# FFN gate/up eviction under deferred normalisation: the rstd row multiply moves from Pool (on the gate) to Vector (on the up product), with PSUM release semaphores renamed to match

A Trainium2 kernel in raw Bass, reviewed for correctness before it was run.

## The reference

~~~python
import math
import jax, jax.numpy as jnp
from jax import lax
import numpy as np
D_MODEL = 1024
BATCH = 1
SEQ = 1024
DEPTH = 2
S5_WIDTH = 256
S5_GROUP = 16
S5_GROUPS = S5_WIDTH // S5_GROUP
S5_STATE = 64
S5_DT_MIN = 0.001
S5_DT_MAX = 0.1
DSA_HEADS = 8
DSA_HEAD_DIM = 64
DSA_WIDTH = DSA_HEADS * DSA_HEAD_DIM
DSA_KV_DIM = 64
IDX_HEADS = 4
IDX_DIM = 64
DSA_TOPK_MAX = 256
Q_BLOCK = 128
RET_HEADS = 4
RET_HEAD_DIM = 64
RET_WIDTH = RET_HEADS * RET_HEAD_DIM
RET_CHUNK = 128
ROPE_BASE = 10000.0
REL_BUCKETS = 32
REL_MAX_DIST = 128
D_FF = ((8 * D_MODEL // 3 + 255) // 256) * 256
MIX_WIDTH = S5_WIDTH + DSA_WIDTH + RET_WIDTH
IN_SPLITS = (S5_WIDTH,
             DSA_WIDTH, DSA_KV_DIM, DSA_KV_DIM,
             IDX_HEADS * IDX_DIM, IDX_DIM, IDX_HEADS,
             RET_WIDTH, RET_WIDTH, RET_WIDTH, RET_WIDTH)
IN_WIDTH = sum(IN_SPLITS)
RMS_EPS = 1e-6
GN_EPS = 1e-6
NEG_INF = -1e30
kernel_name = "hybrid_s5_dsa_retention_trunk"
def rmsnorm(x, g):
    xf = x.astype(jnp.float32)
    y = xf * lax.rsqrt(jnp.mean(xf * xf, axis=-1, keepdims=True) + RMS_EPS)
    return (y * g.astype(jnp.float32)).astype(x.dtype)
def t5_bucket(dist):
    n = jnp.maximum(dist, 0)
    max_exact = REL_BUCKETS // 2
    nf = jnp.maximum(n, 1).astype(jnp.float32)
    large = max_exact + (jnp.log(nf / max_exact) / math.log(REL_MAX_DIST / max_exact)
                         * (REL_BUCKETS - max_exact)).astype(jnp.int32)
    large = jnp.minimum(large, REL_BUCKETS - 1)
    return jnp.where(n < max_exact, n, large)
def rotary(x, pos):
    half = x.shape[-1] // 2
    inv = ROPE_BASE ** (-jnp.arange(half, dtype=jnp.float32) / half)
    ang = pos.astype(jnp.float32)[:, None] * inv[None, :]
    cos = jnp.cos(ang)[None, :, None, :]
    sin = jnp.sin(ang)[None, :, None, :]
    x1, x2 = x[..., :half], x[..., half:]
    return jnp.concatenate([x1 * cos - x2 * sin, x2 * cos + x1 * sin], axis=-1)
def s5_mixer(u, a_re, a_im, log_dt, b_re, b_im, c_re, c_im, d_skip, glu_w, glu_b):
    bsz, seq, _ = u.shape
    f32 = jnp.float32
    uf = u.astype(f32).reshape(bsz, seq, S5_GROUPS, S5_GROUP)
    ar, ai = a_re.astype(f32), a_im.astype(f32)
    dt = jnp.exp(log_dt.astype(f32))[:, None]
    mag = jnp.exp(ar * dt)
    ang = ai * dt
    abr, abi = mag * jnp.cos(ang), mag * jnp.sin(ang)
    den = ar * ar + ai * ai
    nr, ni = abr - 1.0, abi
    cr = (nr * ar + ni * ai) / den
    ci = (ni * ar - nr * ai) / den
    br, bi = b_re.astype(f32), b_im.astype(f32)
    bbr = cr[..., None] * br - ci[..., None] * bi
    bbi = cr[..., None] * bi + ci[..., None] * br
    xr = jnp.einsum('blgp,gnp->blgn', uf, bbr)
    xi = jnp.einsum('blgp,gnp->blgn', uf, bbi)
    a_r = jnp.broadcast_to(abr, (1, seq, S5_GROUPS, S5_STATE))
    a_i = jnp.broadcast_to(abi, (1, seq, S5_GROUPS, S5_STATE))
    def combine(e1, e2):
        a1r, a1i, b1r, b1i = e1
        a2r, a2i, b2r, b2i = e2
        return (a2r * a1r - a2i * a1i,
                a2r * a1i + a2i * a1r,
                a2r * b1r - a2i * b1i + b2r,
                a2r * b1i + a2i * b1r + b2i)
    _, _, hr, hi = lax.associative_scan(combine, (a_r, a_i, xr, xi), axis=1)
    y = (jnp.einsum('blgn,gpn->blgp', hr, c_re.astype(f32))
         - jnp.einsum('blgn,gpn->blgp', hi, c_im.astype(f32))
         + d_skip.astype(f32)[None, None] * uf)
    y = jax.nn.gelu(y.reshape(bsz, seq, S5_WIDTH))
    y = y * jax.nn.sigmoid(y @ glu_w.astype(f32) + glu_b.astype(f32))
    return y.astype(u.dtype)
def dsa_attention(q, k, v, q_idx, k_idx, w_idx, rel_bias):
    f32 = jnp.float32
    bsz, seq = q.shape[0], q.shape[1]
    k_sel = min(DSA_TOPK_MAX, seq // 4)
    n_blk = seq // Q_BLOCK
    def to_blocks(a):
        return jnp.swapaxes(a.reshape((bsz, n_blk, Q_BLOCK) + a.shape[2:]), 0, 1)
    kidx = k_idx.astype(f32)
    key_pos = jnp.arange(seq, dtype=jnp.int32)
    scale = DSA_HEAD_DIM ** -0.5
    def block(args):
        qb, qib, wb, start = args
        q_pos = start + jnp.arange(Q_BLOCK, dtype=jnp.int32)
        dots = jnp.einsum('bqhd,bsd->bqhs', qib.astype(f32), kidx) * (IDX_DIM ** -0.5)
        score = jnp.einsum('bqhs,bqh->bqs', jax.nn.relu(dots), wb.astype(f32)) * (IDX_HEADS ** -0.5)
        causal = key_pos[None, None, :] <= q_pos[None, :, None]
        score = jnp.where(causal, score, NEG_INF)
        _, sel = lax.top_k(score, k_sel)
        flat = sel.reshape(bsz, Q_BLOCK * k_sel, 1)
        kg = jnp.take_along_axis(k, flat, axis=1).reshape(bsz, Q_BLOCK, k_sel, DSA_KV_DIM)
        vg = jnp.take_along_axis(v, flat, axis=1).reshape(bsz, Q_BLOCK, k_sel, DSA_KV_DIM)
        dist = q_pos[None, :, None] - sel
        bias = jnp.moveaxis(rel_bias[t5_bucket(dist)], -1, 2)
        logits = (jnp.einsum('bqhd,bqkd->bqhk', qb, kg).astype(f32) * scale
                  + bias.astype(f32))
        logits = jnp.where((dist >= 0)[:, :, None, :], logits, NEG_INF)
        p = jax.nn.softmax(logits, axis=-1).astype(v.dtype)
        return jnp.einsum('bqhk,bqkd->bqhd', p, vg)
    starts = jnp.arange(n_blk, dtype=jnp.int32) * Q_BLOCK
    out = lax.map(block, (to_blocks(q), to_blocks(q_idx), to_blocks(w_idx), starts))
    return jnp.swapaxes(out, 0, 1).reshape(bsz, seq, DSA_WIDTH)
def retention(q, k, v, g, gn_w):
    f32 = jnp.float32
    bsz, seq, _ = q.shape
    nc = seq // RET_CHUNK
    pos = jnp.arange(seq, dtype=jnp.int32)
    shp = (bsz, seq, RET_HEADS, RET_HEAD_DIM)
    qf = rotary(q.astype(f32).reshape(shp), pos)
    kf = rotary(k.astype(f32).reshape(shp), pos) * (RET_HEAD_DIM ** -0.5)
    vf = v.astype(f32).reshape(shp)
    cshp = (bsz, nc, RET_CHUNK, RET_HEADS, RET_HEAD_DIM)
    qc, kc, vc = qf.reshape(cshp), kf.reshape(cshp), vf.reshape(cshp)
    gamma = 1.0 - 2.0 ** (-5.0 - jnp.arange(RET_HEADS, dtype=f32))
    log_g = jnp.log(gamma)
    i = jnp.arange(RET_CHUNK, dtype=f32)
    diff = i[:, None] - i[None, :]
    decay = jnp.where(diff >= 0, jnp.exp(log_g[:, None, None] * jnp.maximum(diff, 0.0)), 0.0)
    qk = jnp.einsum('bnihd,bnjhd->bnhij', qc, kc) * decay[None, None]
    inner = jnp.einsum('bnhij,bnjhd->bnihd', qk, vc)
    wk = jnp.exp(log_g[:, None] * (RET_CHUNK - 1.0 - i)[None, :])
    kv = jnp.einsum('bnjhd,hj,bnjhe->bnhde', kc, wk, vc)
    g_chunk = jnp.exp(log_g * RET_CHUNK)[None, :, None, None]
    def step(state, kv_n):
        return g_chunk * state + kv_n, state
    init = jnp.zeros((bsz, RET_HEADS, RET_HEAD_DIM, RET_HEAD_DIM), f32)
    _, prev = lax.scan(step, init, jnp.swapaxes(kv, 0, 1))
    prev = jnp.swapaxes(prev, 0, 1)
    wq = jnp.exp(log_g[:, None] * (i + 1.0)[None, :])
    cross = jnp.einsum('bnihd,bnhde->bnihe', qc, prev) * wq.T[None, None, :, :, None]
    o = (inner + cross).reshape(shp)
    mu = jnp.mean(o, axis=-1, keepdims=True)
    var = jnp.mean(jnp.square(o - mu), axis=-1, keepdims=True)
    o = ((o - mu) * lax.rsqrt(var + GN_EPS)).reshape(bsz, seq, RET_WIDTH) * gn_w.astype(f32)
    return (jax.nn.silu(g.astype(f32)) * o).astype(q.dtype)
def setup_inputs(seed: int = 0) -> dict:
    key = jax.random.key(seed)
    ks = jax.random.split(key, 24)
    f32 = jnp.float32
    nrm = lambda k, s: jax.random.normal(k, s, f32)
    G, N, P = S5_GROUPS, S5_STATE, S5_GROUP
    lo, hi = math.log(S5_DT_MIN), math.log(S5_DT_MAX)
    return {
        "x": nrm(ks[0], (BATCH, SEQ, D_MODEL)),
        "w_in": nrm(ks[1], (DEPTH, D_MODEL, IN_WIDTH)) * D_MODEL ** -0.5,
        "w_out": nrm(ks[2], (DEPTH, MIX_WIDTH, D_MODEL)) * MIX_WIDTH ** -0.5,
        "norm_mix": 1.0 + 0.02 * nrm(ks[3], (DEPTH, D_MODEL)),
        "ssm_a_re": -0.5 + 0.01 * nrm(ks[4], (DEPTH, G, N)),
        "ssm_a_im": math.pi * jnp.arange(N, dtype=f32)[None, None, :] + 0.01 * nrm(ks[5], (DEPTH, G, N)),
        "ssm_log_dt": lo + (hi - lo) * jax.random.uniform(ks[6], (DEPTH, G), f32),
        "ssm_b_re": nrm(ks[7], (DEPTH, G, N, P)) * (2.0 * P) ** -0.5,
        "ssm_b_im": nrm(ks[8], (DEPTH, G, N, P)) * (2.0 * P) ** -0.5,
        "ssm_c_re": nrm(ks[9], (DEPTH, G, P, N)) * (2.0 * N) ** -0.5,
        "ssm_c_im": nrm(ks[10], (DEPTH, G, P, N)) * (2.0 * N) ** -0.5,
        "ssm_d": nrm(ks[11], (DEPTH, G, P)),
        "ssm_glu_w": nrm(ks[12], (DEPTH, S5_WIDTH, S5_WIDTH)) * S5_WIDTH ** -0.5,
        "ssm_glu_b": 0.01 * nrm(ks[13], (DEPTH, S5_WIDTH)),
        "rel_bias": 0.5 * nrm(ks[14], (REL_BUCKETS, DSA_HEADS)),
        "ret_gn": 1.0 + 0.02 * nrm(ks[15], (DEPTH, RET_WIDTH)),
        "norm_ffn": 1.0 + 0.02 * nrm(ks[16], (DEPTH, D_MODEL)),
        "w_ffn_in": nrm(ks[17], (DEPTH, D_MODEL, 2 * D_FF)) * D_MODEL ** -0.5,
        "w_ffn_out": nrm(ks[18], (DEPTH, D_FF, D_MODEL)) * D_FF ** -0.5,
        "norm_final": 1.0 + 0.02 * nrm(ks[19], (D_MODEL,)),
    }
def reference(x, w_in, w_out, norm_mix, ssm_a_re, ssm_a_im, ssm_log_dt, ssm_b_re, ssm_b_im,
              ssm_c_re, ssm_c_im, ssm_d, ssm_glu_w, ssm_glu_b, rel_bias, ret_gn,
              norm_ffn, w_ffn_in, w_ffn_out, norm_final):
    bsz, seq, _ = x.shape
    split_pts = [int(s) for s in np.cumsum(IN_SPLITS)[:-1]]
    for l in range(DEPTH):
        h = rmsnorm(x, norm_mix[l])
        proj = h @ w_in[l]
        (u, dq, dk, dv, iq, ik, iw, rq, rk, rv, rg) = jnp.split(proj, split_pts, axis=-1)
        y_a = s5_mixer(u, ssm_a_re[l], ssm_a_im[l], ssm_log_dt[l], ssm_b_re[l], ssm_b_im[l],
                       ssm_c_re[l], ssm_c_im[l], ssm_d[l], ssm_glu_w[l], ssm_glu_b[l])
        y_b = dsa_attention(dq.reshape(bsz, seq, DSA_HEADS, DSA_HEAD_DIM), dk, dv,
                            iq.reshape(bsz, seq, IDX_HEADS, IDX_DIM), ik, iw, rel_bias)
        y_c = retention(rq, rk, rv, rg, ret_gn[l])
        mix = jnp.concatenate([y_a, y_b.astype(x.dtype), y_c], axis=-1)
        x = x + mix @ w_out[l]
        h = rmsnorm(x, norm_ffn[l])
        gate, up = jnp.split(h @ w_ffn_in[l], 2, axis=-1)
        x = x + (jax.nn.silu(gate) * up) @ w_ffn_out[l]
    return rmsnorm(x, norm_final)
_drawn_inputs = setup_inputs
def setup_inputs(seed=0):
    import zlib
    import numpy as np
    out = dict(_drawn_inputs(seed))
    spreads = {}
    factors = {'ssm_a_re': 64.0,
     'ssm_a_im': 24.32,
     'ssm_log_dt': 200.0,
     'ssm_b_re': 32.616,
     'ssm_b_im': 33.512,
     'ssm_c_re': 32.768,
     'ssm_c_im': 33.16,
     'ssm_glu_b': 64.0,
     'ret_gn': 5.481,
     'norm_final': 22.936,
     'norm_ffn': 3.91}
    for name, (base, spread) in spreads.items():
        noise = np.random.default_rng([zlib.crc32(name.encode()), seed]).standard_normal(out[name].shape)
        drawn = base * np.exp(spread * noise) if base else spread * noise
        out[name] = __import__('jax').numpy.asarray(drawn.astype(out[name].dtype))
    for name, factor in factors.items():
        out[name] = (out[name] * factor).astype(out[name].dtype)
    return out
~~~

## The kernel before

This version passed the check below.

Parts that the change does not touch are left out, as marked.

~~~python
from contextlib import ExitStack
import numpy as np
import concourse.bass as bass
from concourse import mybir
ALU = mybir.AluOpType
ACTF = mybir.ActivationFunctionType
F32 = mybir.dt.float32
F32R = mybir.dt.float32r
AX_X = mybir.AxisListType.X
ds = bass.ds
P = 128
T, D, DEPTH = 1024, 1024, 2
HALF = 512
KT = D // P
TT = HALF // P
NB = T // P
D_FF = 2816
FF_CHUNKS = (4, 6, 6, 6)
TOPK = 256
ROUNDS = TOPK // 8
HEADS, DH = 8, 64
PAIRS = HEADS // 2
IDX_HEADS = 4
RH = 4
BUCKETS = 32
EPS = 1e-6
NONCAUSAL = -1e38
TAKEN = -3e38
MASKED = -1e31
S5_STEPS = 8
NK = [P * (b + 1) for b in range(NB)]
C_Q, C_K, C_V, C_IQ, C_IK, C_IW, C_RET = 256, 768, 832, 896, 1152, 1216, 1220
U_VK, U_II, U_IQ, U_RET, U_Q, N_PROJ = 2, 3, 4, 6, 14, 18
N_OUT = 8
FFN = []
# ... lines 36 to 43 left out
LAST_CHUNK = len(FF_CHUNKS) - 1
FFN_AT = [sum(FF_CHUNKS[:c]) for c in range(len(FF_CHUNKS))]
UNITS = 4 * (N_PROJ + N_OUT + len(FFN))
GROUPS = {"A": (0, 1), "B": (1, 1), "C": (2, 2), "D": (4, 2), "E": (6, 1), "F": (7, 1),
          "C0": (2, 1), "C1": (3, 1), "D0": (4, 1), "D1": (5, 1)}
RET_BANKS = "ABEF"
# ... lines 50 to 87 left out
def plan():
    counter = [0]
    def window(kind, l, h):
        n = {"proj": N_PROJ, "mixout": N_OUT, "ffn": len(FFN)}[kind]
        u = counter[0]
# ... lines 93 to 163 left out
PLAN = plan()
GEMMS = {"proj": N_PROJ, "mixout": N_OUT, "ffn": len(FFN)}
UNIT = [step[:4] for step in PLAN if step[0] in GEMMS and step[3] < GEMMS[step[0]]]
def unit_bank(kind, i):
    return "AB"[i % 2]
def unit_width(u):
    kind, _, _, i = UNIT[u]
    return P * FF_CHUNKS[FFN[i][1]] if kind == "ffn" and FFN[i][0] == "down" else 1024
def deferred(kind, l, h):
    return (kind, l, h) == ("proj", 1, 1) or kind == "ffn" and (l, h) != (0, 1)
def mix_order(l):
# ... lines 175 to 178 left out
LOADED = []
# ... lines 180 to 228 left out
def build_trunk(nc, x, w_in, w_out, norm_mix, a_re, a_im, log_dt, b_re, b_im, c_re, c_im, ssm_d, glu_w,
                glu_b, rel_bias, ret_gn, norm_ffn, w_ffn_in, w_ffn_out, norm_final, const, out, at):
    ctx = ExitStack()
    with ctx:
        def sb(name, shape, dt=F32, where=None):
            return (where or ctx).enter_context(nc.sbuf_tensor(name, shape, dt))
# ... lines 235 to 288 left out
        Z = part(area, 0, (2, 8, 4, 32), "p (c m q e) -> p c m q e", c=2, m=8, q=4)
# ... lines 290 to 322 left out
                self.prob = where[:, 0:heads * n].rearrange("p (r c) -> p r c", r=heads)
                self.probT = where[:, heads * n:2 * heads * n].rearrange("p (r c) -> p r c", r=heads)
                where, a = (area, 0) if self.first else (scratch, 4 * n)
                b = a + (heads - 1) * n
                self.masks = where[:, a:b].rearrange("p (r c) -> p r c", c=n)
                self.spread = where[:, b:b + 512]
                self.near = where[:, b + 512:b + 768]
                self.banks = ("C0", "C1", "D0", "D1") if self.first else ("C", "D")
            def mask(self, b, n, first=0, last=None):
                last = NK[b] if last is None else last
                if n:
                    return self.masks[:, n - 1, first:last]
                return (score[b] if b >= 2 else self.near)[:, first:last]
        attention = {(l, h): Attention(l, h) for l in range(DEPTH) for h in range(2)}
        psum = ctx.enter_context(nc.psum_tensor("psum", [P, 4096], F32))
        x_dram = nc.dram_tensor("x_half", [2, P, KT * HALF], F32).ap()
        bias_dram = nc.dram_tensor("bias_rows", [HEADS, 384], F32).ap()
        def bank(group, a=0, b=None):
            first, n = GROUPS[group]
            return psum[:, first * 512 + a:first * 512 + (n * 512 if b is None else b)]
        def mix_source(h, k):
            cols = slice(h * HALF, (h + 1) * HALF)
            return uy[:, k, cols] if k < 2 else ao[:, k - 2, :] if k < 6 else ret_o[:, k - 6, :]
        def fill_tmp(where, k):
            return tmp[:, k % 4, :] if where == "tmp" else scratch[:, (k % 4) * HALF:(k % 4 + 1) * HALF]
        def w_lo(u, n=1024):
            return low[:, u % 3, 0:n]
        names = ["ident_loaded", "gains_loaded", "gains_turned", "gains_ready", "const_loaded", "rel_loaded", "params_loaded", "s5_loaded", "raw_loaded0", "raw_loaded1",
                 "raw_loaded2", "hi_ready", "weights_ready", "unit_done", "boot_turned", "boot_dve", "boot_act",
                 "tok_ready", "mean_ready", "rstd_ready", "diag_ready", "spread_ready", "norm_tmp", "h_hi_ready",
                 "h_lo_pool", "h_lo_dve", "k_out", "ik_out", "k_doubled", "ik_doubled", "square_ready", "ssq_added", "sums_ready", "row_ready", "tile_read", "gated", "gate_scaled", "proj_out", "rin_act",
                 "rin_dve", "vw_turned", "vw_ready", "bias_full", "brow_ready", "bias_stored", "bias_loaded",
                 "dt_ready", "angle_ready", "trig_ready", "sc_turned", "sct_ready", "dots_c", "dots_d",
                 "relu_ready", "score_added", "mask_ready", "mask0_ready", "mask1_ready", "logits_c", "logits_d",
                 "nmax_ready", "p_ready", "turned_c", "turned_d", "ptc_ready", "ptd_ready", "values_ready",
                 "rinv_ready", "rows_full", "rbc_ready", "mat_ready", "rot_ready", "rq_turned", "rk_turned",
                 "rq_ready", "rk_ready", "qs_ready", "qk_full", "inner_ready", "o_full", "o_out", "kv_full",
                 "state_ready", "silu_ready", "gvar_ready", "gstd_ready", "ret_out", "ro_turned", "ret_ready",
                 "z_ready", "v_turned_c", "v_turned_d", "vt_c", "vt_d", "k_full", "kt_ready", "v_full", "ht_c",
                 "ht_ready", "hprev_ready", "y_full", "y_ready", "glu_c", "glu_d", "sig_ready", "y_gated",
                 "gate_ready", "atmp_ready", "a_hi_ready", "a_lo_ready", "x_added", "x1_stored", "x_out0",
                 "x_out1", "x_in0", "x_in1", "xa_loaded", "q_moved", "final_loaded", "final_turned", "final_out",
                 "out_stored0", "out_stored1", "out_stored2", "act_chain", "dve_chain", "pool_chain",
                 "round_step"] + [f"xtok_loaded{t}" for t in range(NB)]
        sems = {n: ctx.enter_context(nc.semaphore(n)) for n in names}
        block = ctx.enter_context(nc.Block())
        rows = w_in.rearrange("l (k p) c -> l p k c", p=P)
        rows_out = w_out.rearrange("l (k p) c -> l p k c", p=P)
        rows_gu = w_ffn_in.rearrange("l (k p) c -> l p k c", p=P)
        rows_down = w_ffn_out.rearrange("l (k p) c -> l p k c", p=P)
        def x_tiles(h, a, b):
            return x_dram[h][:, a * HALF:b * HALF].rearrange("p (k c) -> p k c", c=HALF)
        @block.sync
        def _(eng):
            st = Counts()
            def load(u):
                if u >= UNITS:
                    return
                kind, l, h, i = UNIT[u]
                if u >= 3:
                    eng.wait_ge(sems["unit_done"], u - 2)
                width = 512 if kind == "proj" and U_RET <= i < U_Q else P
                dst = w_raw[:, u % 3, 0:unit_width(u)].rearrange("p (k c) -> p k c", c=width)
                if kind == "mixout":
                    sources = [rows_out[l, :, :, i * P:(i + 1) * P]]
                elif kind == "ffn":
                    what, c, f = FFN[i]
                    o = (FFN_AT[c] + f) * P
                    if what == "gate":
                        sources = [rows_gu[l, :, :, o:o + P]]
                    elif what == "up":
# ... lines 394 to 458 left out
            for step in PLAN:
                what = step[0]
                if what in GEMMS:
# ... lines 462 to 464 left out
                    if kind == "proj" and i in (U_VK + 2, U_II + 2):
                        cols = slice(h * HALF, (h + 1) * HALF)
                        n = 2 * l + h
                        if i == U_VK + 2:
                            eng.wait_ge(sems["k_out"], n + 1)
                            eng.dma_start(kT[0:64, cols], kT[64:128, cols]).then_inc(sems["k_doubled"], 16)
                        else:
                            eng.wait_ge(sems["ik_out"], n + 1)
                            eng.dma_start(ikT[64:128, cols], ikT[0:64, cols]).then_inc(sems["ik_doubled"], 16)
                    if kind == "mixout" and (l, h) == (0, 0) and i == 4:
                        eng.dma_start(qT[:, :, :], q_next).then_inc(sems["q_moved"], 16)
                    if kind == "ffn" and i and FFN[i - 1][0] == "down":
                        st.add("x_added")
                        _, c, m = FFN[i - 1]
                        if c == LAST_CHUNK:
# ... lines 480 to 484 left out
                            if h == 0 and m == KT - 1:
                                if l == 0:
                                    eng.wait_ge(sems["x1_stored"], 16)
                                eng.wait_ge(sems["square_ready"], st.now("square_ready"))
                                for g in range(2):
                                    load_group(g, 1)
# ... lines 491 to 520 left out
                elif step[:2] == ("dma", "swap_x"):
                    eng.wait_ge(sems["h_lo_dve"], st.now("h_lo_dve"))
                    for g in range(2):
                        store_group(g, 1)
# ... lines 525 to 538 left out
        def _(eng):
# ... lines 540 to 553 left out
            def add_square(m):
                n = st.add("square_ready")
                if 0 < m < KT - 1:
                    eng.wait_ge(sems["square_ready"], n)
                    if m > 1:
                        eng.wait_ge(sems["ssq_added"], st.now("ssq_added"))
                    eng.tensor_tensor(ssq[:, :], ssq[:, :], tmp[:, 2 + m % 2, :], ALU.add).then_inc(sems["ssq_added"], 1)
                    st.add("ssq_added")
            def masks(l, h, b, j):
# ... lines 563 to 582 left out
                            sems[f"mask{n % 2}_ready"], 1)
                    return
                if j == 0:
                    eng.tensor_copy(at_.near, score[b][:, far:nk]).then_inc(sems["pool_chain"], 1)
                    for n in range(1, heads):
                        eng.tensor_copy(at_.mask(b, n, 0, far), score[b][:, 0:far])
                    eng.wait_ge(sems["pool_chain"], st.add("pool_chain"))
                for n in range(heads):
                    eng.tensor_tensor(at_.mask(b, n, far, nk), at_.near, bias_win[:, 2 * j + n, ::-1], ALU.add).then_inc(
                        sems[f"mask{n % 2}_ready"], 1)
            for step in PLAN:
                what = step[0]
                if what == "fillnorm":
                    if step[2:4] == (0, 0):
                        weight_lo(0)
                    for k in range(KT):
                        tile_lo(k, fill_tmp(step[4], k))
                elif what == "fillraw" and step[2]:
                    st.add("h_hi_ready", KT)
                elif what == "fillmix":
                    for k in mix_order(step[1]):
                        tile_lo(k, mix_source(step[2], k))
                elif what in GEMMS:
                    kind, l, h, i, u = step
                    if i < GEMMS[kind]:
                        weight_lo(u + 1)
                    if kind == "mixout" and i:
                        add_square(i - 1)
                    if kind == "ffn" and i:
                        did, c, f = FFN[i - 1]
                        if did == "gate" and deferred(kind, l, h):
                            eng.wait_ge(sems["gate_ready"], st.add("gate_ready"))
                            eng.tensor_tensor(gate, gate, row, ALU.mult).then_inc(sems["gate_scaled"], 1)
                        elif did == "gate":
                            st.add("gate_ready")
                        if did == "up":
                            if (l, h, c, f) == (0, 0, 0, 0):
                                eng.wait_ge(sems["q_moved"], 16)
                            eng.wait_ge(sems["a_hi_ready"], st.add("a_hi_ready"))
                            eng.tensor_tensor(a_lo[:, f, :], atmp, a_hi[:, f, :].bitcast(F32), ALU.subtract).then_inc(
                                sems["a_lo_ready"], 1)
                        if did == "down" and c == LAST_CHUNK:
                            add_square(f)
                            if h == 0:
                                tile_lo(f, mix_source(1, f))
                            elif l == 0:
                                st.add("h_hi_ready")
                elif what == "attend":
                    _, l, h, b, j, s = step
                    if s == 0 and j == 0:
                        masks(l, h, b, 0)
                    elif s == 1 and j + step_pairs(l, h) < PAIRS:
                        masks(l, h, b, j + step_pairs(l, h))
        @block.scalar
        def _(eng):
            st = Counts()
            act = eng.activation
            def prep(u):
                if u >= UNITS:
                    return
                n = unit_width(u)
                if u >= 2:
                    eng.wait_ge(sems["unit_done"], u - 1)
                eng.wait_ge(sems[f"raw_loaded{u % 3}"], LOADED[u])
                act(w_hi[:, u % 2, 0:n], w_raw[:, u % 3, 0:n], ACTF.Copy).then_inc(sems["hi_ready"], 1)
            def square(m, tile):
                eng.wait_ge(sems["x_added"], st.now("x_added"))
                if m == 0:
                    if st.now("sums_ready"):
                        eng.wait_ge(sems["sums_ready"], st.now("sums_ready"))
                    act(ssq[:, :], tile, ACTF.Square).then_inc(sems["square_ready"], 1)
                else:
                    if m == 1:
                        eng.wait_ge(sems["h_lo_pool"], st.now("h_lo_pool"))
                        eng.wait_ge(sems["h_lo_dve"], st.now("h_lo_dve"))
                        if st.now("a_lo_ready"):
                            eng.wait_ge(sems["a_lo_ready"], st.now("a_lo_ready"))
                    if m == 2:
                        eng.wait_ge(sems["vw_turned"], st.now("vw_turned"))
                        if st.now("atmp_ready"):
                            eng.wait_ge(sems["atmp_ready"], st.now("atmp_ready"))
                    if m > 2:
                        eng.wait_ge(sems["ssq_added"], st.now("ssq_added") - 1)
                    act(tmp[:, 2 + m % 2, :], tile, ACTF.Square).then_inc(sems["square_ready"], 1)
                    st.add("ssq_added", int(m < KT - 1))
            def tile_hi(k, src):
                act(h_hi[:, k, :], src, ACTF.Copy).then_inc(sems["h_hi_ready"], 1)
            def raw_hi(k, gain):
                act(h_hi[:, k, :], xs[:, k, :], ACTF.Copy, scale=gains[:, gain, k:k + 1]).then_inc(sems["h_hi_ready"], 1)
            def tile_free(k, u=None):
                if k < KT - 1:
                    eng.wait_ge(sems["tile_read"], st.now("tile_read") + k + 1)
                elif u is not None:
                    eng.wait_ge(sems["unit_done"], u)
            def evict_proj(l, h, j, u):
                g = unit_bank("proj", j)
                cols = slice(h * HALF, (h + 1) * HALF)
                if U_RET <= j < U_Q:
                    if j in (U_RET + 3, U_Q - 1):
# ... lines 682 to 687 left out
                        for t in (0, 2):
                            act(r_in[:, t, a:a + 2, :].rearrange("p a c -> p (a c)"), bank(RET_BANKS[t]), ACTF.Copy,
                                scale=scale[t]).then_inc(sems["rin_act"], 1)
                    return
                if deferred("proj", l, h):
                    return
                eng.wait_ge(sems["unit_done"], u)
                if j == U_VK:
                    act(kT[64:128, cols], bank(g)[64:128, :], ACTF.Copy, scale=DH ** -0.5).then_inc(sems["k_out"], 1)
                    act(gate[0:64, :], bank(g)[0:64, :], ACTF.Copy).then_inc(sems["proj_out"], 1)
                elif j == U_II:
                    act(ikT[0:64, cols], bank(g)[0:64, :], ACTF.Copy).then_inc(sems["ik_out"], 1)
                    act(gate[64:128, :], bank(g)[64:128, :], ACTF.Copy).then_inc(sems["proj_out"], 1)
                else:
                    src = bank(g)
# ... lines 703 to 707 left out
                    else:
                        dst = (q_next if (l, h) == (0, 1) else qT)[:, j - U_Q, :]
                    act(dst, src, ACTF.Copy).then_inc(sems["proj_out"], 1)
            def proj(l, h, i, u):
                if i:
# ... lines 713 to 719 left out
            def mixout(l, h, i, u):
                if i < N_OUT:
                    prep(u + 1)
                if i:
                    st.add("x_added")
                    square(i - 1, xs[:, i - 1, :])
            def ffn(l, h, i, u):
                did, c, f = FFN[i - 1] if i else (None, 0, 0)
                later = deferred("ffn", l, h)
                if did == "gate" and not later:
                    eng.wait_ge(sems["unit_done"], u)
                    if st.now("atmp_ready"):
                        eng.wait_ge(sems["atmp_ready"], st.now("atmp_ready"))
                    act(gate, bank(unit_bank("ffn", i - 1)), ACTF.Silu).then_inc(sems["gate_ready"], 1)
                if i < len(FFN):
                    prep(u + 1)
                if did == "gate" and later:
                    eng.wait_ge(sems["gated"], st.add("gated"))
                    if st.now("atmp_ready"):
                        eng.wait_ge(sems["atmp_ready"], st.now("atmp_ready"))
                    act(gate, scaled, ACTF.Silu).then_inc(sems["gate_ready"], 1)
                if did == "up":
                    st.add("a_lo_ready")
                    eng.wait_ge(sems["atmp_ready"], st.add("atmp_ready"))
                    act(a_hi[:, f, :], atmp, ACTF.Copy).then_inc(sems["a_hi_ready"], 1)
                if did == "down":
                    st.add("x_added")
# ... lines 747 to 758 left out
            def boot(t):
                put, done = boot_blocks(t)
                if put is not None:
                    eng.wait_ge(sems[f"xtok_loaded{put}"], 16)
                    if put == TT:
                        eng.wait_ge(sems["diag_ready"], 1)
                        eng.wait_ge(sems["h_lo_pool"], KT // 2)
                        eng.wait_ge(sems["h_lo_dve"], KT // 2)
                    if st.now("tok_ready"):
                        eng.wait_ge(sems["tok_ready"], st.now("tok_ready"))
# ... lines 769 to 854 left out
            def retention(l, h, s):
                if s == 3:
                    if (l, h) == (0, 0):
                        eng.wait_ge(sems["bias_stored"], 16)
                    else:
                        eng.wait_ge(sems["h_lo_pool"], st.now("h_lo_pool"))
                        eng.wait_ge(sems["h_lo_dve"], st.now("h_lo_dve"))
                    eng.wait_ge(sems["rq_turned"], st.add("rq_turned"))
                    act(rqT, bank("C").rearrange("p (a c) -> p a c", a=2), ACTF.Copy).then_inc(sems["rq_ready"], 1)
# ... lines 864 to 887 left out
            for step in PLAN:
# ... lines 889 to 923 left out
                elif what == "spread":
                    st.add("spread_ready")
                    if step[1] == "row":
                        eng.wait_ge(sems["spread_ready"], st.now("spread_ready"))
                        act(row, bank("F"), ACTF.Copy).then_inc(sems["row_ready"], 1)
                elif what == "proj":
                    proj(*step[1:])
# ... lines 931 to 953 left out
        def _(eng):
            st = Counts()
            tt, ts, stt = eng.tensor_tensor, eng.tensor_scalar, eng.scalar_tensor_tensor
            MUL, ADD, SUB, MAX = ALU.mult, ALU.add, ALU.subtract, ALU.max
# ... lines 958 to 963 left out
            def tile_lo(k, src):
                n = st.add("h_hi_ready")
                if k % 2:
                    eng.wait_ge(sems["h_hi_ready"], n)
                    tt(h_lo[:, k, :], src, h_hi[:, k, :].bitcast(F32), SUB).then_inc(sems["h_lo_dve"], 1)
            def boot(t):
                _, done = boot_blocks(t)
# ... lines 971 to 977 left out
            def rstd(which):
# ... lines 979 to 981 left out
                else:
                    eng.wait_ge(sems["sums_ready"], st.add("sums_ready"))
                    link(ts(tok4[:, :], bank("F", 0, TT), 1.0 / D, EPS, MUL, ADD))
                eng.reciprocal(tok4[:, :], tok4[:, :]).then_inc(sems["mean_ready"], 1)
# ... lines 986 to 996 left out
            def fillnorm(src, gain, u, where):
# ... lines 998 to 1009 left out
                if st.now("ssq_added"):
                    eng.wait_ge(sems["ssq_added"], st.now("ssq_added"))
                for k in (0, 1, 2, 3, -1, 4, 5, -3, 6, 7, -5, -7):
                    if k >= 0:
# ... lines 1014 to 1030 left out
            def proj(l, h, i, u):
                if i in (U_RET + 4, U_Q):
                    a = 0 if i < U_Q else 2
                    eng.wait_ge(sems["unit_done"], u)
                    for t in (1, 3):
                        dst = r_in[:, t, a:a + 2, :].rearrange("p a c -> p (a c)")
                        if deferred("proj", l, h):
                            ins = ts(dst, bank(RET_BANKS[t]), tok4[:, t:t + 1], None, MUL)
                        else:
                            ins = eng.tensor_copy(dst, bank(RET_BANKS[t]))
                        ins.then_inc(sems["rin_dve"], 1)
                if deferred("proj", l, h) and i and not U_RET <= i - 1 < U_Q:
                    scale_out(h, i - 1, u)
            def scale_out(h, j, u):
                g = unit_bank("proj", j)
                cols = slice(h * HALF, (h + 1) * HALF)
                eng.wait_ge(sems["unit_done"], u)
                eng.wait_ge(sems["row_ready"], st.now("row_ready"))
                if j < U_VK:
                    dst = uy[:, j, :].rearrange("p (j c) -> p j c", j=8)[:, :, 64 * h:64 * h + 64]
                    ins = tt(dst, bank(g).rearrange("p (c j) -> p j c", j=8), row.rearrange("p (c j) -> p j c", j=8), MUL)
                elif j == U_VK:
                    stt(kT[64:128, cols], bank(g)[64:128, :], DH ** -0.5, row[64:128, :], MUL, MUL).then_inc(
                        sems["k_out"], 1)
                    ins = tt(gate[0:64, :], bank(g)[0:64, :], row[0:64, :], MUL)
                elif j == U_II:
                    tt(ikT[0:64, cols], bank(g)[0:64, :], row[0:64, :], MUL).then_inc(sems["ik_out"], 1)
                    ins = tt(gate[64:128, :], bank(g)[64:128, :], row[64:128, :], MUL)
                else:
                    ins = tt(iqT[:, j - U_IQ, :] if j < U_RET else qT[:, j - U_Q, :], bank(g), row, MUL)
                ins.then_inc(sems["proj_out"], 1)
            def mixout(l, h, i, u):
                if i:
                    m = i - 1
                    eng.wait_ge(sems["unit_done"], u)
                    if m % 4 == 0:
                        eng.wait_ge(sems[f"x_in{m // 4}"], st.add(f"x_in{m // 4}", 16))
                    add_x(m, unit_bank("mixout", m))
                    st.add("ssq_added", int(0 < m < KT - 1))
            def ffn(l, h, i, u):
                did, c, f = FFN[i - 1] if i else (None, 0, 0)
                g = unit_bank("ffn", i - 1)
                later = deferred("ffn", l, h)
                if did == "gate" and later:
                    eng.wait_ge(sems["unit_done"], u)
                    eng.wait_ge(sems["row_ready"], st.now("row_ready"))
                    if st.now("gate_ready"):
                        eng.wait_ge(sems["gate_ready"], st.now("gate_ready"))
                    tt(scaled, bank(g), row, MUL).then_inc(sems["gated"], 1)
                elif did == "up":
                    eng.wait_ge(sems["unit_done"], u)
                    st.add("gate_ready")
                    if later:
                        eng.wait_ge(sems["gate_scaled"], st.add("gate_scaled"))
                    else:
                        eng.wait_ge(sems["gate_ready"], st.now("gate_ready"))
                    if st.now("a_lo_ready"):
                        eng.wait_ge(sems["a_lo_ready"], st.now("a_lo_ready"))
                    st.add("a_lo_ready")
                    tt(atmp, bank(g), gate, MUL).then_inc(sems["atmp_ready"], 1)
                elif did == "down":
                    eng.wait_ge(sems["unit_done"], u)
                    add_x(f, g)
                    if c == LAST_CHUNK:
                        st.add("ssq_added", int(0 < f < KT - 1))
                        if (l, h) == (0, 1):
                            raw_lo(f, 1)
                        if h == 0:
                            tile_lo(f, mix_source(1, f))
                            if f == KT - 1:
                                st.add("h_lo_pool", KT // 2)
                                st.add("h_lo_dve", KT // 2)
            def scores(l, h, s):
                if s == 0:
                    return
                b, pair = max(2, TT * h) + (s - 1) // 2, (s - 1) % 2
                if s == 1:
                    eng.wait_ge(sems["const_loaded"], 16)
                    eng.wait_ge(sems["vw_ready"], 2 * l + h + 1)
                for r, g in enumerate("CD"):
                    i = 2 * pair + r
                    w = vw[:, b, 64 + i:65 + i]
                    eng.wait_ge(sems["relu_ready"], st.add("relu_ready"))
                    if i == 0:
                        ins = ts(score[b], bank(g, 0, NK[b]), w, 0.0, MUL, ADD)
                    else:
                        ins = stt(score[b], bank(g, 0, NK[b]), w, score[b], MUL, ADD)
                    ins.then_inc(sems["score_added"], 1)
                    eng.wait_ge(sems["score_added"], st.add("score_added"))
                if pair:
# ... lines 1121 to 1161 left out
            def retention(l, h, s):
# ... lines 1163 to 1171 left out
                if s == 0:
                    eng.wait_ge(sems["rin_act"], 4 * (2 * l + h) + 2)
                    tt(ta, x1, trig("sin"), MUL)
                    link(tt(tb, x2, trig("sin"), MUL))
# ... lines 1176 to 1236 left out
            PR, PI = 20, 30
            RR, RI = 40, 48
# ... lines 1239 to 1460 left out
        def _(eng):
# ... lines 1462 to 1475 left out
            def leave(g, sem, n=1):
                count = st.add(sem, n)
                first, banks = GROUPS[g]
                for b in range(first, first + banks):
                    kept[b] = [(sem, count)]
            def unit(g, u, sem, last=False):
                hi, lo = w_hi[:, u % 2, :], w_lo(u)
                eng.wait_ge(sems["weights_ready"], u + 1)
# ... lines 1484 to 1499 left out
                else:
                    for k in range(KT):
# ... lines 1502 to 1505 left out
                        if last and k < KT - 1:
                            ins.then_inc(sems["tile_read"], 1)
                ins.then_inc(sems["unit_done"], 1)
                leave(g, sem)
            def ret_unit(i, u):
# ... lines 1511 to 1523 left out
                if j == 3:
                    for t, g in enumerate(RET_BANKS):
                        leave(g, "rin_dve" if t % 2 else "rin_act")
            def proj(l, h, i, u):
                if i == N_PROJ:
                    return
                if U_RET <= i < U_Q:
                    ret_unit(i, u)
                    return
                unit(unit_bank("proj", i), u, "proj_out", i == N_PROJ - 1)
                out_at[i, h] = st.now("proj_out")
                if i == U_II + 1:
                    eng.wait_ge(sems["proj_out"], out_at[U_II, h])
                    take("E")
                    for t in range(TT):
                        ins = eng.transpose(bank("E", t * P, (t + 1) * P), gate[:, t * P:(t + 1) * P], ident)
                    ins.then_inc(sems["vw_turned"], 1)
                    leave("E", "vw_ready")
            def mixout(l, h, i, u):
                if i < N_OUT:
                    unit(unit_bank("mixout", i), u, "x_added", i == N_OUT - 1)
            def ffn(l, h, i, u):
                if i == len(FFN):
                    if h == 0:
                        fresh[0] = range(KT), by_both
                    elif l == 0:
                        fresh[0] = range(KT), by_dve
                    return
                what, c, f = FFN[i]
                g = unit_bank("ffn", i)
                if what == "gate":
                    unit(g, u, "gated" if deferred("ffn", l, h) else "gate_ready")
                elif what == "up":
                    unit(g, u, "atmp_ready")
                else:
                    n = FF_CHUNKS[c]
                    made = (2 * l + h) * sum(FF_CHUNKS) + FFN_AT[c] + n
                    hi, lo = w_hi[:, u % 2, :], w_lo(u)
                    if f == 0:
                        eng.wait_ge(sems["a_lo_ready"], made - 1)
                    eng.wait_ge(sems["weights_ready"], u + 1)
                    take(g)
                    for k in range(n):
                        w = slice(k * P, (k + 1) * P)
                        if f == 0 and k == n - 1:
                            eng.wait_ge(sems["a_hi_ready"], made)
                        mm(bank(g), hi[:, w], a_hi[:, k, :], k == 0, False)
                        mm(bank(g), lo[:, w], a_hi[:, k, :], False, False)
                        if f == 0 and k == n - 1:
                            eng.wait_ge(sems["a_lo_ready"], made)
                        ins = mm(bank(g), hi[:, w], a_lo[:, k, :], False, k == n - 1)
                    ins.then_inc(sems["unit_done"], 1)
                    leave(g, "x_added")
            def boot(t):
                put, _ = boot_blocks(t)
                if put is None:
                    return
                g = "CD"[put % 2]
                if put == 0:
                    eng.wait_ge(sems["ident_loaded"], 16)
                if put == TT - 1:
                    n = 2 * DEPTH * KT
                    eng.wait_ge(sems["gains_loaded"], 32)
                    eng.transpose(bank("E", 0, n), gain_rows, ident[0:n, 0:n]).then_inc(sems["gains_turned"], 1)
# ... lines 1588 to 1594 left out
            def sums():
                eng.wait_ge(sems["ssq_added"], st.add("ssq_added", KT - 2))
                eng.wait_ge(sems["square_ready"], st.add("square_ready", KT))
                take("F")
                for t in range(TT):
                    mm(bank("F", t, t + 1), ssq[:, t * P:(t + 1) * P], ones[:, 0:1], True, False)
                    ins = mm(bank("F", t, t + 1), atmp[:, t * P:(t + 1) * P], ones[:, 0:1], False, True)
                ins.then_inc(sems["sums_ready"], 1)
                leave("F", "mean_ready")
            def spread(what):
                eng.wait_ge(sems["diag_ready"], st.add("diag_ready"))
                take("F")
                mm(bank("F"), ones, scaled, True, True).then_inc(sems["spread_ready"], 1)
                if what == "row":
                    leave("F", "row_ready")
                else:
# ... lines 1611 to 1621 left out
            def s5(l, s):
# ... lines 1623 to 1656 left out
                if r == 2:
                    if hh == 0:
                        eng.wait_ge(sems["proj_out"], out_at[1, 1])
                    take("C", "D")
                    for c in range(2):
# ... lines 1662 to 1686 left out
            def scores(l, h, s):
# ... lines 1688 to 1691 left out
                if s == 0:
                    eng.wait_ge(sems["proj_out"], out_at[U_IQ + 1, h])
                    eng.wait_ge(sems["ik_doubled"], 16 * (2 * l + h + 1))
                q = slice((b % TT) * P, (b % TT + 1) * P)
                take("C", "D")
# ... lines 1697 to 1725 left out
            def attend(l, h, b, j, s):
                at_, nk = attention[l, h], NK[b]
                first = j == 0 and b == TT * h
                if s == 0:
# ... lines 1730 to 1733 left out
                    if first:
                        eng.wait_ge(sems["proj_out"], out_at[U_Q + PAIRS - 1, h])
                        eng.wait_ge(sems["k_doubled"], 16 * (2 * l + h + 1))
                        if (l, h) == (0, 1):
                            eng.wait_ge(sems["q_moved"], 16)
# ... lines 1739 to 1764 left out
            def retention(l, h, s):
# ... lines 1766 to 1788 left out
                if 4 <= s < 8:
# ... lines 1790 to 1792 left out
                    if c == 0:
                        eng.wait_ge(sems["qs_ready"], st.add("qs_ready"))
                        eng.wait_ge(sems["rin_act"], st.now("rin_act"))
                    eng.wait_ge(sems["inner_ready"], st.now("inner_ready"))
                    if c or h:
# ... lines 1798 to 1885 left out
_INS = ['x', 'w_in', 'w_out', 'norm_mix', 'ssm_a_re', 'ssm_a_im', 'ssm_log_dt', 'ssm_b_re', 'ssm_b_im',
        'ssm_c_re', 'ssm_c_im', 'ssm_d', 'ssm_glu_w', 'ssm_glu_b', 'rel_bias', 'ret_gn', 'norm_ffn',
        'w_ffn_in', 'w_ffn_out', 'norm_final']
def kernel(**inputs):
# ... lines 1890 to 1895 left out
    for name in _INS:
        a = _np.ascontiguousarray(inputs[name])
        arrays[f"in_{name}_dram"] = a
        args.append(nc.dram_tensor(f"in_{name}_dram", a.shape, _mybir.dt.from_np(a.dtype), kind="ExternalInput").ap())
    tables, at = constants()
    arrays["tables_dram"] = tables
    args.append(nc.dram_tensor("tables_dram", tables.shape, _mybir.dt.float32, kind="ExternalInput").ap())
    args.append(nc.dram_tensor("out_0_dram", (1, T, D), _mybir.dt.float32, kind="ExternalOutput").ap())
# ... lines 1904 to 1907 left out
~~~

## The change

In the deferred FFN passes, the row scale for the up half was applied by Pool to the activated gate, which put a Pool hop between the Silu and the product. The change has Vector scale the up result straight out of PSUM into `atmp`, then multiply by the gate in SBUF. The PSUM bank is now handed back to the tensor engine at the first of the two multiplies through a new semaphore `up_scaled`, without waiting for the Silu. Pool loses its gate work, and the non-deferred pass keeps its single multiply.

~~~diff
--- before.py
+++ after.py
@@ -349,9 +349,9 @@
             return low[:, u % 3, 0:n]
         names = ["ident_loaded", "gains_loaded", "gains_turned", "gains_ready", "const_loaded", "rel_loaded", "params_loaded", "s5_loaded", "raw_loaded0", "raw_loaded1",
                  "raw_loaded2", "hi_ready", "weights_ready", "unit_done", "boot_turned", "boot_dve", "boot_act",
                  "tok_ready", "mean_ready", "rstd_ready", "diag_ready", "spread_ready", "norm_tmp", "h_hi_ready",
-                 "h_lo_pool", "h_lo_dve", "k_out", "ik_out", "k_doubled", "ik_doubled", "square_ready", "ssq_added", "sums_ready", "row_ready", "tile_read", "gated", "gate_scaled", "proj_out", "rin_act",
+                 "h_lo_pool", "h_lo_dve", "k_out", "ik_out", "k_doubled", "ik_doubled", "square_ready", "ssq_added", "sums_ready", "row_ready", "tile_read", "gated", "up_scaled", "proj_out", "rin_act",
                  "rin_dve", "vw_turned", "vw_ready", "bias_full", "brow_ready", "bias_stored", "bias_loaded",
                  "dt_ready", "angle_ready", "trig_ready", "sc_turned", "sct_ready", "dots_c", "dots_d",
                  "relu_ready", "score_added", "mask_ready", "mask0_ready", "mask1_ready", "logits_c", "logits_d",
                  "nmax_ready", "p_ready", "turned_c", "turned_d", "ptc_ready", "ptd_ready", "values_ready",
@@ -609,13 +609,8 @@
                     if kind == "mixout" and i:
                         add_square(i - 1)
                     if kind == "ffn" and i:
                         did, c, f = FFN[i - 1]
-                        if did == "gate" and deferred(kind, l, h):
-                            eng.wait_ge(sems["gate_ready"], st.add("gate_ready"))
-                            eng.tensor_tensor(gate, gate, row, ALU.mult).then_inc(sems["gate_scaled"], 1)
-                        elif did == "gate":
-                            st.add("gate_ready")
                         if did == "up":
                             if (l, h, c, f) == (0, 0, 0, 0):
                                 eng.wait_ge(sems["q_moved"], 16)
                             eng.wait_ge(sems["a_hi_ready"], st.add("a_hi_ready"))
@@ -1078,17 +1073,20 @@
                         eng.wait_ge(sems["gate_ready"], st.now("gate_ready"))
                     tt(scaled, bank(g), row, MUL).then_inc(sems["gated"], 1)
                 elif did == "up":
                     eng.wait_ge(sems["unit_done"], u)
-                    st.add("gate_ready")
-                    if later:
-                        eng.wait_ge(sems["gate_scaled"], st.add("gate_scaled"))
-                    else:
-                        eng.wait_ge(sems["gate_ready"], st.now("gate_ready"))
                     if st.now("a_lo_ready"):
                         eng.wait_ge(sems["a_lo_ready"], st.now("a_lo_ready"))
                     st.add("a_lo_ready")
-                    tt(atmp, bank(g), gate, MUL).then_inc(sems["atmp_ready"], 1)
+                    st.add("gate_ready")
+                    if later:
+                        tt(atmp, bank(g), row, MUL).then_inc(sems["up_scaled"], 1)
+                        eng.wait_ge(sems["up_scaled"], st.add("up_scaled"))
+                        eng.wait_ge(sems["gate_ready"], st.now("gate_ready"))
+                        tt(atmp, atmp, gate, MUL).then_inc(sems["atmp_ready"], 1)
+                    else:
+                        eng.wait_ge(sems["gate_ready"], st.now("gate_ready"))
+                        tt(atmp, bank(g), gate, MUL).then_inc(sems["atmp_ready"], 1)
                 elif did == "down":
                     eng.wait_ge(sems["unit_done"], u)
                     add_x(f, g)
                     if c == LAST_CHUNK:
@@ -1553,9 +1551,9 @@
                 g = unit_bank("ffn", i)
                 if what == "gate":
                     unit(g, u, "gated" if deferred("ffn", l, h) else "gate_ready")
                 elif what == "up":
-                    unit(g, u, "atmp_ready")
+                    unit(g, u, "up_scaled" if deferred("ffn", l, h) else "atmp_ready")
                 else:
                     n = FF_CHUNKS[c]
                     made = (2 * l + h) * sum(FF_CHUNKS) + FFN_AT[c] + n
                     hi, lo = w_hi[:, u % 2, :], w_lo(u)
~~~

## The check

The check is the build for the chip, then a run in the instruction-level simulator with its race detector on. The run must end, and the outputs must be finite and agree with the reference within bounds. The ways it can end:

A. it passes
B. a data race: two accesses to the same memory (SBUF, PSUM or DRAM) that nothing orders, a PSUM bank conflict among them
C. a semaphore race: a wait that different increments can meet, or an increment or clear that is not ordered with a wait and can change what the wait sees
D. deadlock or hang: instructions wait on each other for ever, whether the build finds the cycle, the simulator stops, or the run times out
E. NaN or inf turns up in an output or on the way
F. wrong values: finite, but they differ from the reference by more than the check allows
G. a read of memory that was never written or still holds another tile's data, or an access out of bounds
H. the build refuses the kernel: no space, an operand or instruction that the hardware rules do not allow, or a check of the builder such as low-precision accumulation
I. the chip stops the program with an error

## The review, before the run

**Deferred data path.** `tt(atmp, bank(g), row, MUL)` is followed by a wait on its own `up_scaled`, then by `gate_ready`, then by `tt(atmp, atmp, gate, MUL)`. The read-after-write on `atmp` is therefore fenced. The result `silu(g*row) * (u*row)` is the old product regrouped, so the numerics hold.

**`atmp` reuse.** The first write now comes before the gate wait, but still after `a_lo_ready` at the count of earlier ups. Pool raises `a_lo_ready` only after `a_hi_ready`, so both readers of `atmp` are done. At the first up of a pass, `unit_done` and the earlier `row_ready` chain cover older users of that memory. Safe.

**`gate`, `row`, `scaled`.** Scalar rewrites `gate` only after `atmp_ready`, which the second multiply raises. Vector already waited on `row_ready` for the gate unit. `scaled` is still guarded by `gate_ready`. Vector adds `gate_ready` once per up, before the wait. Safe.

**Pool.** The visible Pool code uses its `gate_ready` count only in the removed branch. `a_lo` still waits on `a_hi_ready`. Safe.

**`up_scaled` counts.** Vector increments it once per deferred up, and the tensor engine counts it once per deferred up. They agree in (0,0), (1,0) and (1,1). No cyclic wait appears.

**`atmp_ready` counts on the tensor engine: the place that deserves the least trust.** `leave` records `count = st.add(sem, n)`, so the count is whatever that engine has added itself. Previously every up added to `atmp_ready`. Now only non-deferred ups do, through `unit(g, u, "up_scaled" if deferred("ffn", l, h) else "atmp_ready")`.

Vector still increments `atmp_ready` on every up, in both branches. `made = (2 * l + h) * sum(FF_CHUNKS) + ...` shows that (0,0) runs before (0,1). `deferred` is true for (0,0) and false only for (0,1).

- (0,0) leaves the semaphore at 4+6+6+6 = 22, while the tensor engine's own count stays 0.
- In (0,1) the first up is left with `("atmp_ready", 1)`. The increment that frees its bank is number 23.
- The counts 1 to 22 are all met before (0,1) starts, so every such `take` is empty.

**Does another chain order the reuse?** Let up f be unit i, in bank `"AB"[i % 2]`. Unit i+2, the next up, writes the same bank and waits on `weights_ready`.

- Those weights come from Scalar's `prep(u + 1)` in step i+1. There `did == "up"`, and `prep` stands above `eng.wait_ge(sems["atmp_ready"], ...)`.
- Pool's `weight_lo(u + 1)` also stands above its `a_hi_ready` wait in that step.
- `prep` waits on `unit_done`, which is tensor progress and says nothing of Vector's read.

None of these chains therefore orders `tt(atmp, bank(g), gate, MUL)` for up f before the first matmul of up f+1. This can happen within each chunk, at up to 3+5+5+5 = 18 places. The last up of the last chunk is covered because the following downs wait on `a_lo_ready` at `made`.

**Contrast with the gate units.** They already had this count offset: `gated` when deferred, `gate_ready` otherwise. It was harmless because Scalar evicts the non-deferred gate before `prep(u + 1)`, so `weights_ready` carries the order. The up units have no such cover.

**How it would show.** The up read normally ends while the intervening gate unit's matmuls run, so values would probably be right. A detector that works by ordering should still report the Vector read of PSUM against the matmul write. The Trainium skill's PSUM page says that hardware does not arbitrate such accesses, and that a same bank and quadrant overlap raises a collision error. A pass would need a detector that credits the stale wait with later increments.

Chances: A 0.12, B 0.79, C 0.03, D 0.01, E 0.005, F 0.02, G 0.01, H 0.01, I 0.005.

Forecast: B

## The result

The version failed with a data race.

~~~text
PsumBankConflict: PSUM bank conflict (core 0): PE WRITE(psum) and the earlier DVE READ(psum) both use PSUM bank 1, partitions 0-31, and nothing orders them: the earlier instruction is DVE instruction #1386 and engine PE is only synchronized with DVE instructions through #1381. Two engines may not access one 2048-byte PSUM bank within the same 32-partition quadrant at the same time, reads included and whether or not their bytes overlap (here partitions 0-127 on DVE and 0-127 on PE): the bank is one single-ported RAM per partition and the hardware does not arbitrate. On trn2 the NEFF runs to completion and NRT reports TRAINIUM_NC_ERROR_TYPE_PSUM_COLLISION (NRT_EXEC_COMPLETED_WITH_ERR, code 1004), a colliding read can return corrupted data and a colliding Activation or DVE write is mostly dropped; measured for every pairing of a PE write, an Activation read or write and a DVE read or write in one block, clean across quadrants and across banks. Order the two with a semaphore wait, or put them on different banks. (neuron-cc's scheduler fences such pairs, in a pass concourse does not run; Tile serializes the accesses to each PSUM bank.)
Prior Instruction I-8083 : DVE TensorTensor wait:S[gate_ready]>=23 out=[dt.float32@tmp_set+1536:[[2048, 128], [1, 512]]] in=[dt.float32@psum_set+512:[[4096, 128], [1, 512]], dt.float32@tmp_set+1024:[[2048, 128], [1, 512]]] op=AluOpType.mult  update:S[atmp_ready]++1
Current Instruction I-16019 :  PE Matmult wait:S[atmp_ready]>=1 out=[dt.float32@psum_set+512:[[4096, 128], [1, 512]]] in=[dt.float32r@h_hi_set:[[4096, 128], [1, 512]], dt.float32r@w_hi_set+1024:[[2048, 128], [1, 128]]] start_tensor_calc=True stop_tensor_calc=False tile_size=(128, 128) tile_position=(0, 0) 
~~~

## The repair

A later version passed the same check. Against the failing version:

~~~diff
--- before.py
+++ after.py
@@ -1543,18 +1543,20 @@
             def ffn(l, h, i, u):
                 if i == len(FFN):
                     if h == 0:
                         fresh[0] = range(KT), by_both
                     elif l == 0:
                         fresh[0] = range(KT), by_dve
                     return
                 what, c, f = FFN[i]
                 g = unit_bank("ffn", i)
+                if what != "down" and deferred("ffn", l, h):
+                    st.add("gate_ready" if what == "gate" else "atmp_ready")
                 if what == "gate":
                     unit(g, u, "gated" if deferred("ffn", l, h) else "gate_ready")
                 elif what == "up":
                     unit(g, u, "up_scaled" if deferred("ffn", l, h) else "atmp_ready")
                 else:
                     n = FF_CHUNKS[c]
                     made = (2 * l + h) * sum(FF_CHUNKS) + FFN_AT[c] + n
                     hi, lo = w_hi[:, u % 2, :], w_lo(u)
                     if f == 0:
~~~

## Why

**The fault.** The tensor engine frees a PSUM bank by counting. `leave` does `count = st.add(sem, n)` and stores `kept[b] = [(sem, count)]`, so the count holds only what that engine has itself added. The change makes the up units add to one of two names:

`unit(g, u, "up_scaled" if deferred("ffn", l, h) else "atmp_ready")`

Vector did not split in the same way. Both new branches end in a multiply with `.then_inc(sems["atmp_ready"], 1)`, so the semaphore still rises on every up, deferred or not. The tensor engine's count for `atmp_ready` now misses the deferred ups.

**The arithmetic.** `deferred` is true for `("ffn", 0, 0)` and false for `(0, 1)`. Pass (0,0) has 4+6+6+6 = 22 ups. At its end the semaphore stands at 22 and the tensor engine's count at 0.

The first up of (0,1) is then left with `("atmp_ready", 1)`. The multiply that reads its bank makes increment 23.

The tool shows both halves:

- The prior instruction is `wait:S[gate_ready]>=23`. It reads `psum_set+512`, which is bank 1 (group B), and writes `tmp_set+1536`, with `update:S[atmp_ready]++1`. By Vector's own count of one `gate_ready` per up, 23 is the first up of (0,1).
- The current one is a matmul with `wait:S[atmp_ready]>=1` and `start_tensor_calc=True`, writing the same bank.

The threshold of 1 was met long before, in (0,0). The matmul is the next unit to take bank B, which is the second up of (0,1) if gate and up units alternate, as the single `gate` tile and the bank rule `"AB"[i % 2]` together suggest.

**No other edge helps.** Scalar's `prep(u + 1)` and Pool's `weight_lo(u + 1)` stand above the waits that follow Vector's read, so `weights_ready` says nothing of it. The message agrees: the read is DVE instruction #1386, and the tensor engine is synchronised only through #1381.

**The repair.** The two added lines are `if what != "down" and deferred("ffn", l, h):` and `st.add("gate_ready" if what == "gate" else "atmp_ready")`. For a deferred up they raise the tensor engine's `atmp_ready` count without recording a bank wait, while the bank itself is still freed by `up_scaled`.

After (0,0) the count is 22. The first up of (0,1) is left with 23, and only the multiply that reads the bank can make that increment. This is a real order, so it cures the race. It corrects all 22 counts of (0,1), including the 3+5+5+5 = 18 places inside chunks.

The `gate_ready` half of the same line did not remove this failure. The tensor engine already skipped `gate_ready` in deferred passes in the version that passed. There Scalar's `act(gate, bank(...), ACTF.Silu)` stands before `prep(u + 1)`, so the weights carry the order. That half makes the gate wait exact. A repair with the `atmp_ready` half alone was not run.

The double multiply and the removal of the Pool branch have no part in the message. Releasing deferred ups through `up_scaled` was at fault only in that the `atmp_ready` count was dropped with it. All three remain after the repair.

**Not settled.** The tool printed one conflict, so the other places rest on reading. The order of `FFN` and the body of `take` are in lines left out. Whether the two accesses overlap in time, and whether the values would have been right, no run shows.

## On a chip

It could do harm: the Trainium skill's PSUM page says the hardware does not arbitrate two engines on one bank and quadrant, and that a matmul write against a VectorE read raises a collision error, with the colliding read mostly returning wrong data. Whether the two would meet in time here is not shown; if gate and up units alternate, the matmuls of one gate unit run between them, but nothing makes the read end before they do.

## The review in hindsight

The review was right. The deciding step was to compare the two engines' tallies of `atmp_ready`: Vector increments on every up, while the tensor engine's `leave` now adds only in (0,1). That gave a recorded count of 1 against a true count of 23, the values in the tool message (`atmp_ready>=1` and, by way of `gate_ready>=23`, the 23rd up).

The second useful step was to look for another order before calling it a race. The gate units carried the same offset in the version that passed, and placing Scalar's Silu above `prep(u + 1)` explained why they were covered and the up units were not.

One point was inferred, and nothing contradicts it: that unit i+2 is the next up is taken from the bank rule and the code's shape, since the definition of `FFN` is among the lines left out. The bank in the message agrees with it. The remark that values "would probably be right" rests on no run.

## What to carry to other kernels

When a change moves a buffer's release to a new semaphore in some passes only, recount the old semaphore on both sides: every increment the producer still makes must also be counted by the engine that waits, even in passes where it waits on something else, unless another chain orders the reuse. A wait whose threshold is too low need not hang: it can pass before the increment that matters, and it orders only the increments up to its threshold. Where such an offset already exists without trouble, find the line that covers it before reusing the pattern: here the cover found for the gate units is the eviction that stands before the next weight preparation.
